# A change to a kernel

A Trainium2 kernel in raw Bass. Each change is traced through the code before it is run; then its result is given, and at the end why.

## The inputs

From the reference program:

~~~python
D_MODEL = 1024
BATCH = 1
SEQ = 256
DEPTH = 1
N_MOD = 6
EPS = 1e-6
GM_CHUNK = 128
GM_HEAD = 128
GM_GROUPS = D_MODEL // GM_HEAD
GM_WIDTH = GM_GROUPS * GM_HEAD
SSM_INNER = 2 * D_MODEL
SSM_HEAD_DIM = 64
SSM_HEADS = SSM_INNER // SSM_HEAD_DIM
SSM_GROUPS = 8
SSM_STATE = 128
SSM_CONV = 4
SSM_CHUNK = 128
CONV_DIM = SSM_INNER + 2 * SSM_GROUPS * SSM_STATE
D_FF = 4 * D_MODEL
IN_SIZES = (GM_WIDTH, GM_WIDTH, SSM_INNER, CONV_DIM, SSM_HEADS, D_MODEL, D_MODEL)
IN_WIDTH = sum(IN_SIZES)
MOBA_HEAD_DIM = 64
MOBA_HEADS = (D_MODEL // 2) // MOBA_HEAD_DIM
MOBA_WIDTH = MOBA_HEADS * MOBA_HEAD_DIM
MOBA_BLOCK = 256
MOBA_TOPK = 3
Q_BLOCK = 128
GLA_HEADS = 4
GLA_VAL_DIM = (D_MODEL // 2) // GLA_HEADS
GLA_KEY_DIM = GLA_VAL_DIM // 2
GLA_VWIDTH = GLA_HEADS * GLA_VAL_DIM
GLA_KWIDTH = GLA_HEADS * GLA_KEY_DIM
GLA_GATE_RANK = 16
GLA_GATE_TAU = 16.0
GLA_CHUNK = 64
MIX_WIDTH = MOBA_WIDTH + GLA_VWIDTH
D_FF_2 = 256 * ((8 * D_MODEL // 3 + 255) // 256)
CONV_WIDTH = 3
def setup_inputs(seed=0):
    out = dict(first_inputs(seed))
    for name, value in second_inputs(seed + 1).items():
        if name != "x":
            out[name + "_2"] = value
    return out
def setup_inputs(seed=0):
    import zlib
    import numpy as np
    out = dict(_drawn_inputs(seed))
    spreads = {}
    factors = {'gm_norm_w': 8.0,
     'gm_bs': 3.605,
     'conv_b': 8.0,
     'd_skip': 5.008,
     'ssm_norm_w': 4.883,
     'attn_norm_g_2': 3.033,
     'b_gate_2': 2.853,
     'gla_norm_g_2': 6.55,
     'ffn_norm_g_2': 3.97,
     'conv_b_2': 4.075,
     'final_norm_g_2': 2.848}
    for name, (base, spread) in spreads.items():
        noise = np.random.default_rng([zlib.crc32(name.encode()), seed]).standard_normal(out[name].shape)
        drawn = base * np.exp(spread * noise) if base else spread * noise
        out[name] = jnp.asarray(drawn.astype(out[name].dtype))
    for name, factor in factors.items():
        out[name] = (out[name] * factor).astype(out[name].dtype)
    return out
~~~

## The kernel

This version passes the check below. Parts that the changes do not touch are left out, as marked.

~~~python
from contextlib import ExitStack, contextmanager
import concourse.bass as bass
from concourse import mybir
ALU = mybir.AluOpType
ACT = mybir.ActivationFunctionType
AX_X = mybir.AxisListType.X
F32 = mybir.dt.float32
F32R = mybir.dt.float32r
U32 = mybir.dt.uint32
P = 128
T = 256
TT = T // P
D = 1024
KT = D // P
EPS = 1e-6
NT = 4
SLOTS = 4
# ... lines 18 to 21 left out
FF_TILES = 32
GLU_TILES = 22
# ... lines 24 to 34 left out
STAGES = [("v", 2, 1), ("u", 2, 1), ("xbc", 8, 1), ("zg", 8, 1), ("gm", 2, 1), ("ssm", 2, 2), ("out", 2, 1),
          ("ff1", 8, 1), ("ff2", 2, 4), ("in2", 6, 1), ("out2", 2, 1), ("up", 11, 1), ("down", 2, 3)]
GROUP, _g = {}, 0
for _name, _c, _n in STAGES:
    GROUP[_name] = _g
    _g += _c * _n
MOD_PAIRS_FIRST = 2
N_MOD_FIRST = MOD_PAIRS_FIRST * KT
N_RAW = _g + 8
EVAC_XBC, EVAC_ZG, EVAC_FF1, EVAC_IN2, EVAC_UP = 4, 12, 20, 27, 33
RES_OUT, RES_FF2, RES_OUT2, RES_DOWN = 0, 8, 16, 24
N_READY = 7
UNITS = 6
SCORE_BANK = [0, 2, 3, 0, 2, 0]
# ... lines 49 to 54 stand in the diff
        return g
    if g <= GROUP["gm"]:
        return GROUP["zg"] + 2 * (g - GROUP["zg"]) - 1
    return 8 + g
class Steps:
    def __init__(self, eng, sem):
        self.eng, self.sem, self.base, self.n = eng, sem, 0, 0
    def __call__(self, ins):
        self.n += 1
        ins.then_inc(self.sem, 1)
        self.eng.wait_ge(self.sem, self.base + self.n)
# ... lines 66 to 72 left out
        self.base, self.n = 0, start + trips * per
# ... lines 74 to 78 left out
def two_blocks(nc, panels, x_t, cols_d, square_d, ws_t, bs_rows, wdt_d, wglr_d, wgu_d, rope_d, levels_d, neg_d, out):
    with ExitStack() as ctx:
        def at(name, kb, shape, dt=F32):
            return nc.alloc_sbuf_tensor_at(name, [P] + shape, dt, offset=16896 + int(kb * 1024))
        def sem(name):
            return ctx.enter_context(nc.semaphore(name))
        raw = at("raw", 0, [SLOTS, 1024])
        w_hi = at("w_hi", 16, [SLOTS, 1024], F32R)
        w_lo = at("w_lo", 32, [SLOTS, 1024], F32R)
        mod_first = at("mod_first", 72, [N_MOD_FIRST, 1024])
        xres = at("xres", 48, [KT, T])
        act_hi = at("act_hi", 56, [KT, T], F32R)
        act_lo = at("act_lo", 64, [KT, T], F32R)
# ... lines 92 to 103 left out
        conv_acc = at("conv_acc", 152, [2, NT, T])
# ... lines 105 to 111 left out
        xdt = at("xdt", 168, [2, T])
        c_in = at("c_in", 172, [HPG, P])
        state = at("state", 174, [T])
        xw = at("xw", 175, [T])
        b_tok = at("b_tok", 201, [P])
# ... lines 117 to 124 stand in the diff
        k_sb = at("k_sb", 76, [4, T])
        mv_sb = at("mv_sb", 80, [TT, 512])
        gqk = at("gqk", 84, [4, T])
        gv_sb = at("gv_sb", 88, [TT, 512])
        gr_sb = at("gr_sb", 92, [4, T])
# ... lines 130 to 137 left out
        rope_c = at("rope_c", 127, [2, NT, T])
        q_rot = at("q_rot", 164, [NT, T])
        k_rot = at("k_rot", 168, [NT, T])
        og_stat = at("og_stat", 200.5, [2, GLA_HEADS * TT])
        mix_hi = at("mix_hi", 136, [KT, T], F32R)
        mix_lo = at("mix_lo", 144, [KT, T], F32R)
        prob = at("prob", 152, [6, 512])
        rr_sb = at("rr_sb", 152, [T])
        r1_sb = at("r1_sb", 135, [T])
# ... lines 147 to 154 stand in the diff
        fconv_acc = at("fconv_acc", 125, [2, NT, T])
        glu_sb = at("glu_sb", 133, [2, 2, T])
        cols = at("cols", 176, [NCOLS])
        square = at("square", 178.25, [4, P])
        ones = at("ones", 180.25, [P])
# ... lines 160 to 162 left out
        modc = at("modc", 182.25, [48])
# ... lines 164 to 187 left out
        upto, after, ident = (square[:, i, :] for i in range(3))
        proj_ps = ctx.enter_context(nc.psum_tensor("proj_ps", [P, 2, NT * T], F32))
        aux = ctx.enter_context(nc.psum_tensor("aux", [P, 4, 512], F32))
        landed = [sem(f"landed_{s}") for s in range(SLOTS)]
# ... lines 192 to 194 left out
        taken = sem("taken")
        used = sem("used")
        evac_act = sem("evac_act")
# ... lines 198 to 219 left out
        S = {n: sem(n) for line in names.values() for n in line.split()}
# ... lines 221 to 226 left out
        def _(sp):
            sp.dma_start(cols[:], cols_d).then_inc(S["cols_in"], 16)
            sp.dma_start(wdt[:], wdt_d).then_inc(S["wdt_in"], 16)
            for j in range(2):
                sp.dma_start(xres[:, 4 * j:4 * j + 4, :], x_t[:, 4 * j:4 * j + 4, :]).then_inc(x_in[j], 16)
            def load_mod(half, rs):
                for r in rs:
                    for a in range(2):
                        dst = mod_first[:, half * KT + 2 * r:half * KT + 2 * r + 2, 512 * a:512 * a + 512]
                        sp.dma_start(dst, panels[(2 * a + half) * SLOTS + r].rearrange("p (k n) -> p k n", k=2)
                                     ).then_inc(mod_in[half * (KT // 2) + r], 16)
            def free(rg, s):
                sp.wait_ge(taken, rg * SLOTS + (s + 1 - SLOTS))
            def load(rg, s):
                free(rg, s)
                sp.dma_start(raw[:, s, :], panels[bass.ds(rg * SLOTS + (N_MOD_FIRST + s), 1)].rearrange("a p n -> p (a n)")
                             ).then_inc(landed[s], 16)
            def load_mod_pair(rg, first, par, s):
# ... lines 245 to 247 left out
                sp.dma_start(raw[:, s, :].rearrange("p (a n) -> p a n", a=2), pair.rearrange("a p n -> p a n")
                             ).then_inc(landed[s], 16)
            def load_first(n):
                if n >= SLOTS:
                    free(n // SLOTS, n % SLOTS)
                sp.dma_start(raw[:, n % SLOTS, :], panels[N_MOD_FIRST + FIRST_ORDER[n]]).then_inc(landed[n % SLOTS], 16)
# ... lines 254 to 262 left out
            first_mod = GROUP["zg"] + 2
            with sp.Fori(2 * N_HALF // SLOTS, first_mod - 1) as i:
                for s in range(SLOTS):
                    load(i, s)
            with sp.Fori(0, 4) as i:
                for par in range(2):
                    for s in range(SLOTS):
# ... lines 270 to 278 stand in the diff
            sp.wait_ge(S["stored"], 4 * 16)
        def need(eng, s, value):
            if not isinstance(value, int) or value > 0:
                eng.wait_ge(s, value)
# ... lines 283 to 287 left out
        def _(pool):
            step = Steps(pool, S["pool_step"])
            pool.wait_ge(landed[3], 16)
            pool.dma_start(square[:], square_d).then_inc(S["early_in"], 16)
            pool.wait_ge(landed[3], 2 * 16)
            for dst, src in ((wst, ws_t), (bs_sb, bs_rows)):
                pool.dma_start(dst[:], src).then_inc(S["sgu_in"], 16)
# ... lines 295 to 298 left out
            def ssd_side(g, par, first=False):
# ... lines 300 to 308 left out
                if not first:
                    pool.wait_ge(S["g2_ok"], g)
                    nc.gpsimd.tensor_tensor(out=g_sq[:, 0], in0=g_sq[:, 0], in1=g_sq[:, 1], op=ALU.add).then_inc(S["gsq_ok"], 1)
# ... lines 312 to 329 left out
            def sum_squares(n, weighted=False):
                for sq, done, summed in ((tmp_b, "sq_done", "sq_sum"), (tmp_a, "sqw_done", "sqw_sum"))[:1 + weighted]:
                    pool.wait_ge(S[done], (KT * n if sq is tmp_b else 0) + 4)
                    step(nc.gpsimd.tensor_tensor(out=sq[:, 0:2], in0=sq[:, 0:2], in1=sq[:, 2:4], op=ALU.add))
                    nc.gpsimd.tensor_tensor(out=sq[:, 0], in0=sq[:, 0], in1=sq[:, 1], op=ALU.add).then_inc(S[summed], 1)
# ... lines 335 to 337 left out
            pool.wait_ge(used, (GROUP["ff2"] + 8) * SLOTS)
# ... lines 339 to 353 left out
        def _(act):
            def split_hi(g, s, rg=None):
                rg = landed_group(g) if rg is None else rg
                act.wait_ge(landed[s], rg * 16 + 16)
                need(act, used, g * SLOTS + (s + 1 - SLOTS))
                nc.scalar.copy(w_hi[:, s, :], raw[:, s, :]).then_inc(hi_done, 1)
            def split_all(g, rg=None):
                for s in range(SLOTS):
                    split_hi(g, s, rg)
            def evac(dst, g, par, func=ACT.Copy):
                act.wait_ge(used, g * SLOTS + SLOTS)
                if not isinstance(g, int):
                    settle(act)
                src = proj_ps[:, par].rearrange("p (n t) -> p n t", n=dst.shape[1])
                if func == ACT.Copy:
                    return nc.scalar.copy(dst, src).then_inc(evac_act, 1)
                return nc.scalar.activation(dst, src, func).then_inc(evac_act, 1)
            def squares(ks, res=None, weight=None):
                for k in ks:
                    if res is None:
                        act.wait_ge(x_in[k // 4], 16)
                    else:
                        act.wait_ge(S["res_ok"], res + k + 1)
                    nc.scalar.activation(tmp_b[:, k], xres[:, k], ACT.Square).then_inc(S["sq_done"], 1)
                    if weight:
                        nc.scalar.activation(tmp_a[:, k], xres[:, k], ACT.Square, scale=weight(k)).then_inc(S["sqw_done"], 1)
            def unscaled_hi(ks, dst, res, scale):
                for k in ks:
                    act.wait_ge(S["res_ok"], res + k + 1)
                    nc.scalar.activation(dst[:, k], xres[:, k], ACT.Identity, bias=zero8[:, 0:1], scale=scale(k)).then_inc(S["pre_hi"], 1)
# ... lines 384 to 393 left out
            def norm_hi(a, shift, beside, ks=range(KT)):
                for k in ks:
                    act.wait_ge(S["nrm_t"], KT * a + k + 1)
                    nc.scalar.activation(act_hi[:, k], tmp_a[:, k], ACT.Identity, bias=shift(k)).then_inc(S["nrm_hi"], 1)
# ... lines 398 to 416 left out
            def evac_v(j):
                act.wait_ge(used, N_HALF + 2 * j + 2)
                nc.scalar.activation(v_sb[:, :, 512 * j:512 * j + 512], proj_ps[:, j].rearrange("p (n t) -> p n t", n=TT),
                                     ACT.Gelu_apprx_tanh).then_inc(evac_act, 1)
# ... lines 421 to 425 left out
            act.wait_ge(evac_act, 2)
# ... lines 427 to 433 left out
            act.wait_ge(used, 2 * N_HALF)
            nc.scalar.activation(u_sb[:, 0:4], aux[:, 2:4].rearrange("p a (n t) -> p (a n) t", n=2), ACT.Gelu_apprx_tanh
                                 ).then_inc(evac_act, 1)
# ... lines 437 to 450 left out
            def conv_silu(c):
                act.wait_ge(S["conv_done"], NT * (c + 1))
                nc.scalar.activation(xbc[:, NT * c:NT * c + NT], conv_acc[:, c % 2], ACT.Silu).then_inc(S["xbc_done"], 1)
            def last_tap(c, acc, w, b, done, src=None):
                for nt in range(NT):
# ... lines 456 to 458 left out
                    if nt % 2:
                        ins.then_inc(evac_act if nt == NT - 1 else done, 1)
            for c in range(8):
# ... lines 462 to 466 left out
                act.wait_ge(used, (GROUP["xbc"] + c) * SLOTS + SLOTS)
# ... lines 468 to 536 left out
            for dst, src in ((rope_sb, rope_d), (level_sb, levels_d), (neg_sb, neg_d), (wgu, wgu_d), (wglr, wglr_d)):
                act.dma_start(dst[:], src).then_inc(S["late_in"], 16)
# ... lines 539 to 553 left out
            for j in range(2):
# ... lines 555 to 558 left out
                nc.scalar.copy(act_hi[:, 4 * j:4 * j + 4], zg[:, 16 + 4 * j:20 + 4 * j]).then_inc(S["mix_h"], 1)
# ... lines 560 to 568 left out
            def ff1_step(c, par):
# ... lines 570 to 573 left out
                nc.scalar.copy(ff_hi[:, bass.ds(c * NT, NT), :], sq_sb[:, par].rearrange("p (n t) -> p n t", n=NT)
                               ).then_inc(S["ffhi_ok"], 1)
            with act.Fori(0, 4) as i:
                ff1_step(i * 2, 0)
                ff1_step(i * 2 + 1, 1)
            final_w = lambda k: col("final_norm_w", k)
            for g in range(4):
                split_all(GROUP["ff2"] + g + 1)
            scale2 = lambda k: small[:, 88 + k:89 + k]
            act.wait_ge(S["late_in"], 80)
            nc.scalar.copy(wglr_hi[:], wglr[:]).then_inc(S["narrow_hi_ok"], 1)
            unscaled_hi(range(4), pre2_hi, RES_FF2, scale2)
# ... lines 586 to 599 stand in the diff
            root(3, stat[:, 3])
            split_hi(i2 + 1, 0)
            row_scale(2, rr_sb[:])
            norm_hi(2, lambda k: zero8[:, k:k + 1], lambda k: split_hi(i2 + 1, (k + 1) // 2) if k in (1, 3, 5) else None)
            def level_exp(e):
# ... lines 605 to 620 left out
            def turn_part(n, x, par, w):
# ... lines 622 to 626 left out
                if n == 3:
                    ins.then_inc(evac_act, 1)
# ... lines 629 to 650 left out
            def moba_high(half):
                act.wait_ge(S["ym_mm"], half + 1)
                nc.scalar.copy(flat(mix_hi[:, 4 + 2 * half:6 + 2 * half]), aux[:, 2 + half]).then_inc(S["ym_h"], 1)
# ... lines 654 to 668 left out
            nc.scalar.activation(og_stat[:, 0], proj_ps[:, 0, 0:GLA_HEADS * TT], ACT.Sqrt, bias=eps[:]).then_inc(S["og_rt"], 1)
# ... lines 670 to 708 left out
            def gate_silu(c):
                act.wait_ge(S["fc_done"], NT * (c + 1))
                nc.scalar.activation(fconv_acc[:, c % 2, 0:2], fconv_acc[:, c % 2, 0:2], ACT.Silu).then_inc(S["fc_silu"], 1)
            def glu_high(c):
                act.wait_ge(S["glu_f"], c + 1)
                nc.scalar.copy(glu_hi[:, 2 * c:2 * c + 2], glu_sb[:, c % 2]).then_inc(S["glu_h"], 1)
# ... lines 715 to 718 left out
            act.wait_ge(used, (up + 2) * SLOTS)
# ... lines 720 to 725 left out
            for c in range(2, 12):
# ... lines 727 to 732 left out
                if c < 11:
                    act.wait_ge(used, (up + c) * SLOTS + SLOTS)
# ... lines 735 to 744 left out
        def _(dve):
            step = Steps(dve, S["dve_step"])
            tt, ts, stt = nc.vector.tensor_tensor, nc.vector.tensor_scalar, nc.vector.scalar_tensor_tensor
            def split_lo(g, s):
                dve.wait_ge(hi_done, g * SLOTS + (s + 1))
                tt(out=w_lo[:, s, :], in0=raw[:, s, :], in1=w_hi[:, s, :].bitcast(F32), op=ALU.subtract).then_inc(taken, 1)
            def split_all(g):
                for s in range(SLOTS):
                    split_lo(g, s)
            def mod_panel(src, k, done, count, first=0):
                c_k = silu_c[:, k:k + 1]
                if k == first:
                    ts(out=mod_acc[:], in0=src, scalar1=c_k, scalar2=0.0, op0=ALU.mult, op1=ALU.add).then_inc(done, 1)
                else:
                    stt(out=mod_acc[:], in0=src, scalar=c_k, in1=mod_acc[:], op0=ALU.mult, op1=ALU.add).then_inc(done, 1)
# ... lines 760 to 766 left out
            def mod_raw_panel(rg, s, k):
                dve.wait_ge(landed[s], rg * 16 + 16)
                mod_panel(raw[:, s], k, taken, rg * SLOTS + (s + 1))
            def mod_first_evac(half):
                dve.wait_ge(S["mod_mm"], half + 1)
                part = lambda ap: ap.rearrange("p (a n) -> p a n", a=2)[:, :, 4 * half:4 * half + 4]
                tt(out=part(modc[:, 0:16]), in0=part(aux[:, 1, 0:16]), in1=part(col("b_mod", 0, 16)),
                   op=ALU.add).then_inc(S["mod_done"], 1)
                dve.wait_ge(S["mod_done"], half + 1)
            def mod_evac(pair):
                dve.wait_ge(S["mod_mm"], pair + (MOD_PAIRS_FIRST + 1))
                tt(out=modc[:, bass.ds(pair * 8 + 16, 8)], in0=aux[:, 3, 0:8], in1=cols[:, bass.ds(pair * 8 + (COL["b_mod"] + 16), 8)],
                   op=ALU.add).then_inc(S["mod_done"], 1)
# ... lines 780 to 782 left out
            def broadcast(n, src, wait=True):
                tt(out=diag[:], in0=spread(ident, 1, TT), in1=spread(src, 2, P), op=ALU.mult).then_inc(S["rs_done"], 1)
# ... lines 785 to 787 left out
            def norm_apply(a, scale, shift, beside, ks=range(KT), rs=rs_ps):
                for pair in ks[::2]:
# ... lines 790 to 792 left out
                    for k in (pair, pair + 1):
                        dve.wait_ge(S["nrm_hi"], KT * a + k + 1)
                        dve.wait_ge(S["nrm_t"], KT * a + k + 1)
                        stt(out=act_lo[:, k], in0=tmp_a[:, k], scalar=shift(k), in1=act_hi[:, k].bitcast(F32),
                            op0=ALU.add, op1=ALU.subtract).then_inc(S["nrm_lo"], 1)
# ... lines 798 to 800 left out
            def unscaled_lo(ks, hi, lo, scale, count):
                for n, k in enumerate(ks):
                    dve.wait_ge(S["pre_hi"], count + k + 1)
                    stt(out=lo[:, k], in0=xres[:, k], scalar=scale(k), in1=hi[:, k].bitcast(F32), op0=ALU.mult,
                        op1=ALU.subtract).then_inc(S["pre_lo"], 1)
            def softplus_lost(e, u, small_part):
                step(stt(out=small_part, in0=u, scalar=1.0, in1=e, op0=ALU.subtract, op1=ALU.subtract))
            def softplus_add(inverse_u, ln, small_part):
                step(stt(out=small_part, in0=small_part, scalar=-1.0, in1=inverse_u, op0=ALU.mult, op1=ALU.mult))
                step(tt(out=ln, in0=ln, in1=small_part, op=ALU.add))
            def add_residual(par, nts, gate=None, j=None):
                for nt in nts:
                    k = 4 * (par if j is None else j) + nt
                    src = proj_ps[:, par, nt * T:nt * T + T]
                    if gate is None:
                        last = tt(out=xres[:, k], in0=xres[:, k], in1=src, op=ALU.add)
                    else:
# ... lines 818 to 823 stand in the diff
            nc.vector.memset(avg_v[:], 1.0 / P).then_inc(S["ready"], 1)
            nc.vector.memset(eps[:], EPS).then_inc(S["ready"], 1)
            nc.vector.memset(warm[:], 0.0).then_inc(S["ready"], 1)
            nc.vector.memset(zero8[:], 0.0).then_inc(S["ready"], 1)
            for n, (name, credit) in enumerate((("seg_mm", 2), ("cum_mm", 1), ("ecum_ok", 1),
# ... lines 829 to 832 left out
            for k in (8, 32):
                step(ts(out=col("b_mod", k, 8), in0=col("b_mod", k, 8), scalar1=1.0, scalar2=None, op0=ALU.add))
# ... lines 835 to 871 left out
            stt(out=dts[:, 4], in0=dts[:, 3], scalar=-1.0, in1=dts[:, 3], op0=ALU.mult, op1=ALU.max).then_inc(S["dt_abs"], 1)
            split_lo(3, 2)
            dve.wait_ge(S["dt_exp"], 1)
            ts(out=dts[:, 6], in0=dts[:, 5], scalar1=1.0, scalar2=None, op0=ALU.add).then_inc(S["dt_u"], 1)
# ... lines 876 to 896 left out
            dve.wait_ge(evac_act, EVAC_XBC)
# ... lines 898 to 906 left out
            def earlier_taps(c, pair, acc, taps, w, first_tap, last_evac, tap_sem, done, src=None):
                tiles = (2 * pair, 2 * pair + 1)
                behind = (c * NT + 2 * pair) * (taps - 2)
                for n, back in enumerate(range(1, taps)):
                    for nt in tiles:
# ... lines 912 to 914 left out
                        elif n == 0:
                            dve.wait_ge(evac_act, last_evac + c + 1)
# ... lines 917 to 973 left out
            def branch_gm(j):
                dve.wait_ge(S["sig_ok"], 1)
                dve.wait_ge(used, (GROUP["gm"] + j + 1) * SLOTS)
                tt(out=zg[:, 16 + 4 * j:20 + 4 * j], in0=zg[:, 16 + 4 * j:20 + 4 * j],
                   in1=proj_ps[:, j].rearrange("p (n t) -> p n t", n=NT), op=ALU.mult).then_inc(evac_dve, 1)
# ... lines 979 to 1001 left out
            for j in range(2):
# ... lines 1003 to 1008 left out
                dve.wait_ge(used, (GROUP["ssm"] + 2 * j + 2) * SLOTS)
                tt(out=gb, in0=gb, in1=proj_ps[:, j].rearrange("p (n t) -> p n t", n=NT), op=ALU.mult).then_inc(evac_dve, 1)
                dve.wait_ge(evac_dve, 3 + j)
                tt(out=ga, in0=ga, in1=gb, op=ALU.add).then_inc(S["mix_f"], 1)
# ... lines 1013 to 1018 left out
            dve.wait_ge(used, (GROUP["out"] + 1) * SLOTS)
            add_residual(0, range(NT), 16)
            dve.wait_ge(S["bank_done"], 1)
# ... lines 1022 to 1024 left out
            dve.wait_ge(used, (GROUP["out"] + 2) * SLOTS)
            add_residual(1, (2, 3), 16)
            split_lo(GROUP["ff1"], 2)
            dve.wait_ge(S["res_ok"], RES_OUT + KT)
            inverse(1, stat[:, 1])
            broadcast(1, stat[:, 1])
            norm_apply(1, lambda k: modc[:, 32 + k:33 + k], lambda k: modc[:, 24 + k:25 + k], ahead(GROUP["ff1"]))
            def ff1_step(c, par):
                split_all(c + (GROUP["ff1"] + 1))
                dve.wait_ge(evac_act, c + (EVAC_FF1 + 1))
                tt(out=sq_sb[:, par], in0=relu_sb[:, par], in1=relu_sb[:, par], op=ALU.mult).then_inc(S["sq_ok"], 1)
                dve.wait_ge(S["ffhi_ok"], c + 1)
                tt(out=ff_lo[:, bass.ds(c * NT, NT), :], in0=sq_sb[:, par].rearrange("p (n t) -> p n t", n=NT),
                   in1=ff_hi[:, bass.ds(c * NT, NT), :].bitcast(F32), op=ALU.subtract).then_inc(S["ff_ok"], 1)
            with dve.Fori(0, 4) as i:
                ff1_step(i * 2, 0)
                ff1_step(i * 2 + 1, 1)
# ... lines 1042 to 1049 stand in the diff
            dve.wait_ge(S["narrow_hi_ok"], 2)
# ... lines 1051 to 1066 stand in the diff
            step(tt(out=stat[:, 3], in0=stat[:, 2], in1=aux[:, 2, TT:2 * TT], op=ALU.mult))
            tt(out=stat[:, 3], in0=stat[:, 3], in1=stat[:, 2], op=ALU.mult).then_inc(S["ratio_ok"], 1)
            inverse(3, stat[:, 1])
            step(tt(out=stat[:, 1], in0=stat[:, 1], in1=stat[:, 2], op=ALU.mult))
            broadcast(2, stat[:, 1], wait=False)
# ... lines 1072 to 1090 left out
            stt(out=gt[:, 0], in0=og[:, 0:2], scalar=-1.0, in1=og[:, 0:2], op0=ALU.mult, op1=ALU.max).then_inc(S["gx_abs"], 1)
            dve.wait_ge(used, (i2 + 1) * SLOTS)
# ... lines 1093 to 1097 left out
            ts(out=gt[:, 2], in0=gt[:, 1], scalar1=1.0, scalar2=None, op0=ALU.add).then_inc(S["gx_u"], 1)
# ... lines 1099 to 1118 left out
            def level_pick(l):
                dve.wait_ge(S["lev_mm"], l + 1)
                bank = 2 * (l % 2)
# ... lines 1122 to 1133 left out
            def rope_cos(w):
                dve.wait_ge(used, (i2 + 2 + w) * SLOTS)
                tt(out=rope_c[:, w], in0=proj_ps[:, 1 - w].rearrange("p (n t) -> p n t", n=NT), in1=spread(rope_sb[:, 0], 1, NT),
                   op=ALU.mult).then_inc(S["cos_ok"], 1)
            def rope_sin(w, x_rot):
                dve.wait_ge(evac_act, EVAC_IN2 + 2 + w)
                step(tt(out=x_rot[:], in0=x_rot[:], in1=spread(rope_sb[:, 1], 1, NT), op=ALU.mult))
            def rope_sum(w, x, x_rot):
                dve.wait_ge(S["cos_ok"], w + 1)
                tt(out=x[:], in0=rope_c[:, w], in1=x_rot[:], op=ALU.add).then_inc(S["rope_ok"], 1)
# ... lines 1144 to 1181 left out
            def moba_low(half):
                dve.wait_ge(S["ym_h"], half + 1)
                tiles = slice(4 + 2 * half, 6 + 2 * half)
# ... lines 1185 to 1229 left out
            dve.wait_ge(used, GROUP["out2"] * SLOTS + 6)
# ... lines 1231 to 1234 left out
            dve.wait_ge(S["bank_done"], 3)
            add_residual(1, (0, 1))
            lo3((2, 3))
            dve.wait_ge(used, GROUP["out2"] * SLOTS + 8)
# ... lines 1239 to 1243 left out
            dve.wait_ge(S["res_ok"], RES_OUT2 + KT)
# ... lines 1245 to 1250 left out
            dve.wait_ge(used, (up + 1) * SLOTS)
# ... lines 1252 to 1257 left out
            def glu_low(c):
                dve.wait_ge(S["glu_h"], c + 1)
                part = slice(2 * c, 2 * c + 2)
                tt(out=glu_lo[:, part, :], in0=glu_sb[:, c % 2], in1=glu_hi[:, part, :].bitcast(F32),
                   op=ALU.subtract).then_inc(S["glu_ok"], 1)
# ... lines 1263 to 1277 left out
            for c in range(2, 12):
                for s in range(SLOTS):
                    if s >= 2:
                        (glu_product, glu_low)[s - 2](c - 1)
                    elif c > 2:
# ... lines 1283 to 1298 stand in the diff
            for k in range(KT):
                last = stt(out=tmp_a[:, k], in0=xres[:, k], scalar=col("final_g", k), in1=rs_ps, op0=ALU.mult, op1=ALU.mult)
                if k % 2:
                    last.then_inc(S["fin_ok"], 1)
        @block.tensor
        def _(pe):
            mm = nc.tensor.matmul
            def panel(g, s, par, x_hi, x_lo, k0=0, first=False, last=False, rg=None, ks=2, release=1, acc=None, nts=range(NT)):
                rg = landed_group(g) if rg is None else rg
                pe.wait_ge(taken, rg * SLOTS + (s + 1))
                for nt in nts:
                    dst = (proj_ps[:, par] if acc is None else acc)[:, nt * T:nt * T + T]
                    for k in range(ks):
                        hi = w_hi[:, s, k * 512 + nt * P:k * 512 + nt * P + P]
                        lo = w_lo[:, s, k * 512 + nt * P:k * 512 + nt * P + P]
                        xh, xl = x_hi[:, k0 + k], x_lo[:, k0 + k]
                        mm(dst, hi, xh, start=first and k == 0 and nt % 2 == 0, stop=False, skip_group_check=True)
                        mm(dst, hi, xl, start=False, stop=False, skip_group_check=True)
                        ins = mm(dst, lo, xh, start=False, stop=last and k == ks - 1, skip_group_check=True)
# ... lines 1318 to 1323 stand in the diff
                ins.then_inc(S["bank_done"], 1)
                for s in slots:
                    panel(g, s, par, x_hi, x_lo, k0(s), s == first, False, release=release(s), nts=(2, 3))
                    if s == slots[-2]:
                        between()
            def keep_clock(n):
                for _ in range(n):
                    mm(aux[:, 0], ones[:], flat(square[:]), start=True, stop=True)
            def chunk(g, par, rg=None, x_ready=None):
                for s in range(SLOTS):
                    if x_ready:
                        pe.wait_ge(x_ready[0], x_ready[1] + 2 * s + 2)
                    panel(g, s, par, act_hi, act_lo, 2 * s, s == 0, s == SLOTS - 1, rg)
            def token_panel(g, s, par, k0, first=False, last=False):
                pe.wait_ge(taken, landed_group(g) * SLOTS + (s + 1))
# ... lines 1339 to 1346 left out
                ins.then_inc(used, 1)
            def mean_square(n, ks, weighted=False):
                for k in ks:
                    for w, (sq, done, summed) in enumerate(((tmp_b, "sq_done", "sq_sum"), (tmp_a, "sqw_done", "sqw_sum"))[:1 + weighted]):
                        if k == 0:
                            pe.wait_ge(S[summed], 1 if w else n)
                        else:
                            pe.wait_ge(S[done], (0 if w else KT * n) + k + 1)
                        for t in range(TT):
                            ins = mm(aux[:, 2, w * TT + t:w * TT + t + 1], sq[:, k, t * P:t * P + P], avg_d[:, 0:1],
                                     start=k + w + t == 0, stop=k == KT - 1, skip_group_check=True)
                if KT - 1 in ks:
                    ins.then_inc(S["ms_mm"], 1)
# ... lines 1360 to 1399 left out
            for half in range(2):
                for n in range(N_HALF):
                    k0, at_n = 4 * half + 2 * (n % 2), N_HALF * half + n
# ... lines 1403 to 1405 left out
                    if n < 2:
                        pe.wait_ge(S["nrm_lo"], k0 + 2)
# ... lines 1408 to 1415 left out
            pe.wait_ge(evac_act, 2)
# ... lines 1417 to 1420 left out
            pe.wait_ge(evac_act, 3)
# ... lines 1422 to 1430 left out
            for c in range(2):
                pe.wait_ge(evac_act, EVAC_XBC - 1 + c)
                chunk(GROUP["xbc"] + c, c)
            with pe.Fori(0, 3) as i:
                for par in range(2):
                    c = i * 2 + (2 + par)
                    pe.wait_ge(S["conv_done"], c * NT - NT)
                    chunk(c + GROUP["xbc"], par, c + landed_group(GROUP["xbc"]))
            zg0 = landed_group(GROUP["zg"])
            pe.wait_ge(S["conv_done"], 7 * NT)
# ... lines 1441 to 1454 left out
            def ssd(g, par, mod, first=False, last=False):
                x_hi, x_lo = (ya_hi, ya_lo) if last else (act_hi, act_lo)
# ... lines 1457 to 1459 left out
                pe.wait_ge(evac_act, g + EVAC_ZG)
# ... lines 1461 to 1505 left out
                if par == 1:
                    pe.wait_ge(taken, g * (2 * SLOTS) + (zg0 + 3) * SLOTS)
                    mod_sum([aux[:, 3, n:n + 1] for n in range(8)])
            pe.wait_ge(S["sums_ok"], 1)
            pe.wait_ge(S["conv_done"], 8 * NT)
# ... lines 1511 to 1515 left out
            pe.wait_ge(evac_act, EVAC_ZG + 8)
# ... lines 1517 to 1524 left out
            for j in range(2):
                pe.wait_ge(evac_dve, j + 1)
                for g in range(2):
                    for s in range(SLOTS):
                        q = (8 * g + 2 * s) // 4
                        pe.wait_ge(S["yb_ok"], q + 1)
                        panel(GROUP["ssm"] + 2 * j + g, s, j, yb_hi, yb_lo, 8 * g + 2 * s, g == 0 and s == 0, g == 1 and s == 3)
            pe.wait_ge(evac_dve, 3)
            for s in range(SLOTS):
# ... lines 1534 to 1541 stand in the diff
            keep_clock(2)
            pe.wait_ge(S["res_ok"], RES_OUT + KT)
            with pe.Fori(0, 4) as i:
                for par in range(2):
# ... lines 1546 to 1561 stand in the diff
                    for half in range(2):
                        panel(g, s, 0, x_hi, x_lo, 2 * s, s == 0, s == SLOTS - 1, release=half, nts=(2 * half, 2 * half + 1))
                        beside(s, half)
            def beside_in2(s, half):
                if (s, half) == (0, 1):
                    mean_square(2, (6, 7), True)
                if (s, half) == (1, 1):
                    row_of(2)
            def beside_up(s, half):
                if (s, half) == (0, 1):
                    mean_square(3, (0, 4, 5))
                if (s, half) == (1, 0):
                    mean_square(3, (6, 7))
# ... lines 1575 to 1581 stand in the diff
                dst = aux[0:16, 0, 0:T]
                mm(dst, wglr_hi[:, k], pre2_hi[:, k], start=k == 0, stop=False)
                mm(dst, wglr_hi[:, k], pre2_lo[:, k], start=False, stop=False)
                ins = mm(dst, wglr_lo[:, k], pre2_hi[:, k], start=False, stop=k == KT - 1)
            ins.then_inc(S["glr_mm"], 1)
            pe.wait_ge(S["res_ok"], RES_FF2 + KT)
            pe.wait_ge(S["nrm_lo"], 2 * KT + 2)
            panel(i2 + 1, 0, 1, act_hi, act_lo, 0, True)
# ... lines 1590 to 1599 left out
            def level_mm(l):
# ... lines 1601 to 1606 left out
                bank = 2 * (l % 2)
# ... lines 1608 to 1619 left out
            for c in range(2):
                if c == 0:
                    pe.wait_ge(evac_dve, 5)
                else:
                    pe.wait_ge(evac_act, EVAC_IN2 + 2)
# ... lines 1625 to 1627 left out
            def unit(w):
# ... lines 1629 to 1662 left out
            def out2_panel(n):
                j, k0 = OUT2_PANELS[n]
                panel(o2 + n // SLOTS, n % SLOTS, j, mix_hi, mix_lo, k0, k0 == 0, k0 == 6)
            pe.wait_ge(evac_act, EVAC_IN2 + 3)
# ... lines 1667 to 1672 left out
            pe.wait_ge(evac_act, EVAC_IN2 + 4)
            token_panel(i2 + 5, 0, 1, 0, True)
            pe.wait_ge(evac_act, EVAC_IN2 + 5)
# ... lines 1676 to 1702 left out
            pe.wait_ge(evac_act, EVAC_IN2 + 6)
# ... lines 1704 to 1721 left out
            by_banks(o2 + 1, (2, 3), 1, mix_hi, mix_lo, lambda s: 2 * s, between=lambda: None)
            pe.wait_ge(S["res_ok"], RES_OUT2 + KT // 2)
            first_chunk(GROUP["up"], pre3_hi, pre3_lo, KT, beside_up)
            pe.wait_ge(S["res_ok"], RES_OUT2 + KT)
            for c in range(1, 3):
                if c == 2:
                    pe.wait_ge(evac_dve, 6)
                chunk(GROUP["up"] + c, c % 2, x_ready=(S["nrm_lo"], 3 * KT))
            with pe.Fori(0, 4) as i:
                for par in (1, 0):
                    c = i * 2 + (4 - par)
# ... lines 1733 to 1751 stand in the diff
            row_of(5)
def kernel(**inputs):
    import numpy as np
    import concourse.bacc as bacc
    from concourse.bass_utils import run_bass_kernel_spmd
# ... lines 1757 to 1770 left out
    half = GLU_TILES * P
# ... lines 1772 to 1774 left out
    down = np.concatenate([w["w_ffn_down_2"][0], np.zeros((256, D), np.float32)], 0)
# ... lines 1776 to 1780 left out
    def tiles(v):
# ... lines 1782 to 1812 left out
        "panels": stream, "x_t": by_row_tile(w["x"][0].T), "cols": table, "square": square,
# ... lines 1814 to 1824 left out
~~~

## The check

Each version is built for the chip and then run in the instruction-level simulator with its race detector on. The run must end, and the outputs must be finite and agree with the reference within bounds. A version can fail by a data race, a semaphore race, a deadlock, NaN or inf, wrong values, a read of memory that it has not written, or a refusal by the build. The simulator fills memory that was never written with NaN and refuses most reads of bytes that still belong to an earlier tile. The race detector takes semaphore waits and drains, with what follows from them, as order. Queue order serves between TensorE's matmuls and transposes, except in the row-tile case below; on another engine it does not order a compute instruction's write after an earlier compute instruction's read, whatever the distance. It also counts as data races, when nothing orders them, two engines on one PSUM bank and 32-partition quadrant, reads included; two matmuls from different row tiles of one tiling mode into one bank and quadrant; and two Pool instructions in which different Q7 cores both read or both write the same 16 partitions, the cores being counted from each operand's start partition. A wait on an engine's compute instruction covers its earlier compute instructions. Most reads of SBUF or PSUM bytes last written under another tensor's name are refused, padding included.

## Change 1, to the kernel above

~~~diff
--- before.py
+++ after.py
@@ -49,6 +49,8 @@
 FIRST_ORDER = [0, 1, 4, 5, 8, 9, 2, 3, 6, 7, 10, 11]
 PE_MOD = 2
 N_HALF = 6
+FF2_UNIT = [(h, kk) for h in range(2) for kk in range(8)]
+DOWN_UNIT = [(0, 0), (0, 1), (0, 2), (0, 3), (1, 0), (1, 1), 8, 9, 10, (1, 2), (1, 3), 11]
 OUT2_PANELS = [(0, 0), (0, 2), (1, 0), (1, 2), (0, 4), (0, 6), (1, 4), (1, 6)]
 def landed_group(g):
     if g <= GROUP["zg"]:
@@ -117,8 +119,8 @@
         cbm = at("cbm", 201.5, [2, P])
         tmp_a = at("tmp_a", 160, [KT, T])
         tmp_b = at("tmp_b", 168, [KT, T])
-        ff_hi = at("ff_hi", 72, [FF_TILES, T], F32R)
-        ff_lo = at("ff_lo", 104, [FF_TILES, T], F32R)
+        ff_pair = at("ff_pair", 72, [2, FF_TILES, T], F32R)
+        ff_hi, ff_lo = ff_pair[:, 0], ff_pair[:, 1]
         relu_sb = at("relu_sb", 136, [2, NT * T])
         sq_sb = at("sq_sb", 144, [2, NT * T])
         q_sb = at("q_sb", 72, [4, T])
@@ -147,8 +149,8 @@
         pre2_hi = at("pre2_hi", 136, [KT, T], F32R)
         pre2_lo = at("pre2_lo", 144, [KT, T], F32R)
         prob_t = at("prob_t", 164, [6, 512])
-        glu_hi = at("glu_hi", 72, [GLU_TILES, T], F32R)
-        glu_lo = at("glu_lo", 94, [GLU_TILES, T], F32R)
+        glu_pair = at("glu_pair", 72, [2, GLU_TILES, T], F32R)
+        glu_hi, glu_lo = glu_pair[:, 0], glu_pair[:, 1]
         pre3_hi = at("pre3_hi", 94, [KT, T], F32R)
         pre3_lo = at("pre3_lo", 102, [KT, T], F32R)
         up0 = at("up0", 110, [NT, T])
@@ -270,9 +272,30 @@
                         load(i * 4 + (first_mod - 1 + 2 * par), s)
                     for s in range(SLOTS):
                         load_mod_pair(i * 4 + (first_mod + 2 * par), i * 4 + first_mod, par, s)
-            with sp.Fori(first_mod + 15, N_RAW) as i:
+            def load_unit(rg, s, base, h, kk):
+                free(rg, s)
+                at_n = base * SLOTS + N_MOD_FIRST + 4 * (kk // 2)
+                four = panels[at_n:at_n + 4, :, 512 * (kk % 2) + 256 * h:512 * (kk % 2) + 256 * h + 256]
+                sp.dma_start(raw[:, s, :].rearrange("p (k n) -> p k n", k=4), four.rearrange("k p n -> p k n")
+                             ).then_inc(landed[s], 16)
+            ff2, down = landed_group(GROUP["ff2"]), landed_group(GROUP["down"])
+            with sp.Fori(first_mod + 15, ff2) as i:
                 for s in range(SLOTS):
                     load(i, s)
+            for j in range(2):
+                for m, (h, kk) in enumerate(FF2_UNIT):
+                    load_unit(ff2 + 4 * j + m // SLOTS, m % SLOTS, ff2 + 4 * j, h, kk)
+            with sp.Fori(ff2 + 8, down) as i:
+                for s in range(SLOTS):
+                    load(i, s)
+            for j in range(2):
+                for m, unit in enumerate(DOWN_UNIT):
+                    rg, s = down + 3 * j + m // SLOTS, m % SLOTS
+                    if isinstance(unit, tuple):
+                        load_unit(rg, s, down + 3 * j, *unit)
+                    else:
+                        free(rg, s)
+                        sp.dma_start(raw[:, s, :], panels[(down + 3 * j) * SLOTS + N_MOD_FIRST + unit]).then_inc(landed[s], 16)
             for q in range(4):
                 sp.wait_ge(S["fin_ok"], q + 1)
                 sp.dma_start(out[:, 2 * q:2 * q + 2, :], tmp_a[:, 2 * q:2 * q + 2, :]).then_inc(S["stored"], 16)
@@ -586,14 +609,17 @@
             squares(range(4), RES_FF2, final_w)
             for g in range(4, 7):
                 split_all(GROUP["ff2"] + g + 1)
+                if g == 5:
+                    unscaled_hi((4, 5), pre2_hi, RES_FF2, scale2)
+                    squares((4, 5), RES_FF2, final_w)
             root_table()
-            unscaled_hi((4, 5), pre2_hi, RES_FF2, scale2)
-            squares((4, 5), RES_FF2, final_w)
+            unscaled_hi((6,), pre2_hi, RES_FF2, scale2)
+            squares((6,), RES_FF2, final_w)
             i2 = GROUP["in2"]
             for s in range(SLOTS - 1):
                 split_hi(i2, s)
-            squares((6, 7), RES_FF2, final_w)
-            unscaled_hi((6, 7), pre2_hi, RES_FF2, scale2)
+            squares((7,), RES_FF2, final_w)
+            unscaled_hi((7,), pre2_hi, RES_FF2, scale2)
             split_hi(i2, 3)
             root(2)
             act.wait_ge(S["ratio_ok"], 1)
@@ -818,6 +844,19 @@
                         last = stt(out=xres[:, k], in0=src, scalar=modc[:, gate + k:gate + k + 1], in1=xres[:, k],
                                    op0=ALU.mult, op1=ALU.add)
                     last.then_inc(S["res_ok"], 1)
+            def add_unit(par, ks, gate=None):
+                for half in range(2):
+                    for k in ks:
+                        src = proj_ps[:, par, (2 * (k % 2) + half) * T:(2 * (k % 2) + half) * T + T]
+                        if gate is None:
+                            last = tt(out=xres[:, k], in0=xres[:, k], in1=src, op=ALU.add)
+                        else:
+                            last = stt(out=xres[:, k], in0=src, scalar=modc[:, gate + k:gate + k + 1], in1=xres[:, k],
+                                       op0=ALU.mult, op1=ALU.add)
+                        if half:
+                            last.then_inc(S["res_ok"], 1)
+                    if not half:
+                        step(last)
             nc.vector.memset(ones[:], 1.0).then_inc(S["ready"], 1)
             nc.vector.memset(avg_d[:], 1.0 / D).then_inc(S["ready"], 1)
             nc.vector.memset(avg_g[:], 1.0 / 256).then_inc(S["ready"], 1)
@@ -1042,8 +1081,9 @@
             step(tt(out=small[:, 88:96], in0=col("final_norm_w", 0, KT), in1=col("attn_g", 0, KT), op=ALU.mult))
             for g in range(4):
                 split_all(GROUP["ff2"] + g + 1)
-            dve.wait_ge(used, (GROUP["ff2"] + 4) * SLOTS)
-            add_residual(0, range(NT), 40)
+                if g % 2:
+                    dve.wait_ge(used, (GROUP["ff2"] + g + 1) * SLOTS)
+                    add_unit(g // 2, (g - 1, g), 40)
             def lo2(ks):
                 unscaled_lo(ks, pre2_hi, pre2_lo, lambda k: small[:, 88 + k:89 + k], 0)
             lo2(range(4))
@@ -1051,16 +1091,20 @@
             tt(out=wglr_lo[:], in0=wglr[:], in1=wglr_hi[:].bitcast(F32), op=ALU.subtract).then_inc(S["narrow_ok"], 1)
             for g in range(4, 7):
                 split_all(GROUP["ff2"] + g + 1)
+                if g == 5:
+                    dve.wait_ge(used, (GROUP["ff2"] + 6) * SLOTS)
+                    add_unit(0, (4, 5), 40)
+                    lo2((4, 5))
             i2 = GROUP["in2"]
             dve.wait_ge(S["bank_done"], 2)
-            add_residual(1, (0, 1), 40)
+            add_unit(1, (6,), 40)
+            lo2((6,))
             split_lo(i2, 0)
-            lo2((4, 5))
             split_lo(i2, 1)
             dve.wait_ge(used, (GROUP["ff2"] + 8) * SLOTS)
-            add_residual(1, (2, 3), 40)
+            add_unit(1, (7,), 40)
             split_lo(i2, 2)
-            lo2((6, 7))
+            lo2((7,))
             split_lo(i2, 3)
             dve.wait_ge(S["res_ok"], RES_FF2 + KT)
             inverse(2, stat[:, 2])
@@ -1283,16 +1327,23 @@
                         fconv_taps(c - 1, s)
                     if c > 2 or s >= 2:
                         split_lo(up + c + 1, s)
-            for g in range(1, 3):
-                split_all(GROUP["down"] + g + 1)
-            dve.wait_ge(used, (GROUP["down"] + 3) * SLOTS)
-            add_residual(1, range(NT), j=0)
+            down = GROUP["down"]
+            split_all(down + 2)
+            split_lo(down + 3, 0)
+            dve.wait_ge(used, (down + 2) * SLOTS + 1)
+            add_unit(1, (0, 1))
+            for s in range(1, SLOTS):
+                split_lo(down + 3, s)
+            dve.wait_ge(used, (down + 3) * SLOTS)
+            add_unit(0, (2, 3))
             for g in range(3, 5):
-                split_all(GROUP["down"] + g + 1)
+                split_all(down + g + 1)
+            dve.wait_ge(used, (down + 5) * SLOTS + 1)
+            add_unit(1, (4, 5))
             dve.wait_ge(S["bank_done"], 4)
-            add_residual(0, (0, 1), j=1)
-            dve.wait_ge(used, (GROUP["down"] + 6) * SLOTS)
-            add_residual(0, (2, 3), j=1)
+            add_unit(0, (6,))
+            dve.wait_ge(used, (down + 6) * SLOTS)
+            add_unit(0, (7,))
             dve.wait_ge(S["res_ok"], RES_DOWN + KT)
             inverse(5, stat[:, 1])
             broadcast(5, stat[:, 1])
@@ -1318,6 +1369,27 @@
                 if release:
                     ins.then_inc(used, release)
                 return ins
+            def first_k(kk):
+                return 8 * (kk // 2) + kk % 2
+            def unit_panel(g, s, par, x_hi, x_pair, k0, ks, first=False, release=1, tiles=(0, 1), at_tile=0):
+                pe.wait_ge(taken, landed_group(g) * SLOTS + (s + 1))
+                for tile in tiles:
+                    bank = proj_ps[:, par, tile * 512:tile * 512 + 512]
+                    for k in range(ks):
+                        n, k_at = k * 1024 // ks + (at_tile + tile) * P, k0 + k * ks // 2
+                        hi, lo = w_hi[:, s, n:n + P], w_lo[:, s, n:n + P]
+                        mm(bank.rearrange("p (a t) -> p a t", a=2), hi, x_pair[:, :, k_at], start=first and k == 0, stop=False,
+                           skip_group_check=True)
+                        ins = mm(bank[:, T:2 * T], lo, x_hi[:, k_at], start=False, stop=False, skip_group_check=True)
+                if release:
+                    ins.then_inc(used, release)
+                return ins
+            def by_tiles(g, slots, par, x_hi, x_pair, k0, release=lambda s: 1):
+                for s in slots:
+                    ins = unit_panel(g, s, par, x_hi, x_pair, k0(s), 4, release=0, tiles=(0,))
+                ins.then_inc(S["bank_done"], 1)
+                for s in slots:
+                    unit_panel(g, s, par, x_hi, x_pair, k0(s), 4, release=release(s), tiles=(1,))
             def by_banks(g, slots, par, x_hi, x_lo, k0, first=None, between=None, release=lambda s: 1):
                 for s in slots:
                     ins = panel(g, s, par, x_hi, x_lo, k0(s), s == first, False, release=0, nts=(0, 1))
@@ -1534,8 +1606,8 @@
                 pe.wait_ge(S["mix_ok"], s // 2 + 1)
                 panel(GROUP["out"], s, 0, act_hi, act_lo, 2 * s, s == 0, s == 3)
             pe.wait_ge(evac_dve, 4)
-            by_banks(GROUP["out"] + 1, range(SLOTS), 1, act_hi, act_lo, lambda s: 2 * s, 0, lambda: mean_square(1, (0, 4, 5)))
-            keep_clock(1)
+            by_banks(GROUP["out"] + 1, range(SLOTS), 1, act_hi, act_lo, lambda s: 2 * s, 0, lambda: None)
+            mean_square(1, (0, 4, 5))
             mean_square(1, (6, 7))
             keep_clock(1)
             row_of(1)
@@ -1546,16 +1618,19 @@
                     c = i * 2 + par
                     pe.wait_ge(evac_act, c + (EVAC_FF1 - 1))
                     chunk(c + GROUP["ff1"], par, c + landed_group(GROUP["ff1"]), (S["nrm_lo"], KT))
-            for j in range(2):
-                pe.wait_ge(evac_act, EVAC_FF1 + 7 + j)
-                for g in range(4 - j):
-                    for s in range(SLOTS):
-                        pe.wait_ge(S["ff_ok"], (8 * g + 2 * s) // 4 + 1)
-                        panel(GROUP["ff2"] + 4 * j + g, s, j, ff_hi, ff_lo, 8 * g + 2 * s, g == 0 and s == 0, g == 3 and s == 3)
-                        if (j, g, s) == (1, 1, 0):
-                            mean_square(2, (0,), True)
-            by_banks(GROUP["ff2"] + 7, range(SLOTS), 1, ff_hi, ff_lo, lambda s: 24 + 2 * s,
-                     between=lambda: mean_square(2, (4, 5), True))
+            for u in range(4):
+                if u < 2:
+                    pe.wait_ge(evac_act, EVAC_FF1 + 7 + u)
+                else:
+                    pe.wait_ge(S["res_ok"], RES_FF2 + 2 * u - 2)
+                for kk in range(8 - 4 * (u == 3)):
+                    pe.wait_ge(S["ff_ok"], 2 * (kk // 2) + 2)
+                    unit_panel(GROUP["ff2"] + 2 * u + kk // SLOTS, kk % SLOTS, u % 2, ff_hi, ff_pair, first_k(kk), 4, kk == 0)
+                    if (u, kk) == (2, 3):
+                        mean_square(2, (0,), True)
+                    if (u, kk) == (3, 2):
+                        mean_square(2, (4, 5), True)
+            by_tiles(GROUP["ff2"] + 7, range(SLOTS), 1, ff_hi, ff_pair, lambda s: first_k(4 + s))
             def first_chunk(g, x_hi, x_lo, count, beside):
                 for s in range(SLOTS):
                     pe.wait_ge(S["pre_lo"], count + 2 * s + 2)
@@ -1575,7 +1650,7 @@
                 if (s, half) == (2, 0):
                     row_of(4)
             i2 = GROUP["in2"]
-            pe.wait_ge(S["res_ok"], RES_FF2 + KT // 2)
+            pe.wait_ge(S["res_ok"], RES_FF2 + 6)
             first_chunk(i2, pre2_hi, pre2_lo, 0, beside_in2)
             pe.wait_ge(S["narrow_ok"], 2)
             for k in range(KT):
@@ -1733,19 +1808,23 @@
                     pe.wait_ge(S["fc_done"], c * NT - NT)
                     chunk(c + GROUP["up"], par, c + landed_group(GROUP["up"]))
             for j in range(2):
-                par = (j + 1) % 2
-                pe.wait_ge(S["fc_done"], (10 + j) * NT)
-                for g in range(3 - j):
-                    for s in range(SLOTS):
-                        n = g * SLOTS + s
-                        if n == 11:
-                            continue
-                        pe.wait_ge(S["glu_ok"], n + 1)
-                        panel(GROUP["down"] + 3 * j + g, s, par, glu_hi, glu_lo, 2 * n, n == 0, n == 10, release=1 + (n == 10))
-                        if (j, n) == (1, 4):
-                            mean_square(4, (0,))
-            by_banks(GROUP["down"] + 5, range(3), 0, glu_hi, glu_lo, lambda s: 16 + 2 * s,
-                     between=lambda: mean_square(4, (4, 5)), release=lambda s: 1 + (s == 2))
+                for m, unit in enumerate(DOWN_UNIT[:11 - 2 * j]):
+                    g, s = GROUP["down"] + 3 * j + m // SLOTS, m % SLOTS
+                    if m in (0, 4):
+                        h = m // 4
+                        pe.wait_ge(*((S["res_ok"], RES_DOWN + 2 + 2 * h) if j else (S["fc_done"], (10 + h) * NT)))
+                    if isinstance(unit, tuple):
+                        h, kk = unit
+                        pe.wait_ge(S["glu_ok"], 4 * (kk // 2) + 4)
+                        unit_panel(g, s, 1 - h, glu_hi, glu_pair, first_k(kk), 4, kk == 0, release=1 + (m == 10))
+                    else:
+                        pe.wait_ge(S["glu_ok"], unit + 1)
+                        for h in range(2):
+                            unit_panel(g, s, 1 - h, glu_hi, glu_pair, 2 * unit, 2, release=h, at_tile=2 * h)
+                    if (j, m) == (1, 6):
+                        mean_square(4, (0,))
+            by_tiles(GROUP["down"] + 5, (1, 2), 0, glu_hi, glu_pair, lambda s: first_k(1 + s), release=lambda s: s)
+            mean_square(4, (4, 5))
             keep_clock(1)
             mean_square(4, (6, 7))
             keep_clock(1)
~~~

### Trace

1. The hunks in order.
- Constants: `FF2_UNIT`, `DOWN_UNIT`.
- SBUF: `ff_pair` and `glu_pair` at 72, with hi and lo as views.
- SP: `load_unit` gathers quarter columns of four panels into `raw[:, s]`; the loader loop is split in four.
- ACT: order of `unscaled_hi`, `squares` and splits for k = 4..7 in ff2.
- DVE: `add_unit`; the ff2 tail and down tail; waits on `used`, `bank_done`; increments of `res_ok`.
- PE: `first_k`, `unit_panel`, `by_tiles`; `mean_square(1, (0, 4, 5))` moved, one `keep_clock` gone; ff2 and down loops rewritten; in2 entry wait becomes `RES_FF2 + 6`.

2. Group numbers: v 0, u 2, xbc 4, zg 12, gm 20, ssm 22, out 26, ff1 28, ff2 36, in2 44, out2 50, up 52, down 63, `_g` = 69. `landed_group` adds 8: ff2 44, in2 52, down 71, `N_RAW` 77. The new loader runs 29..43, then 44..51 by units, 52..70, then 71..76. Each raw group is loaded once, in order, with the same `free` and one +16 per slot.

3. Space. `ff_pair` takes 2·32·256·4 B = 64 KiB, 72..136, ending where `relu_sb` starts. `glu_pair` takes 44 KiB, 72..116. Addresses of both halves equal the old ones (104 and 94), so the overlaps with `pre3_hi`, `pre3_lo` and `up0` are unchanged. All printed writes go through the views, hence the same name as the reads `x_pair[:, :, k_at]`.

4. Does the gathered data match its multiplication? For ff2 unit (h, kk), the panels are 4·(kk//2)+i, columns 512·(kk%2)+256h. Panel q holds k tiles 2q and 2q+1, so the tiles are 8·(kk//2)+2i+kk%2. `first_k(kk)` is 8·(kk//2)+kk%2 and `k_at` adds k·4//2 = 2k. For kk=3: first 9, then 11, 13, 15; the panels are 4..7, second half, giving 9, 11, 13, 15. Weight column n = 256k + 128·tile fits the `(k n)` layout. Eight units cover 32 tiles.

5. The down plan: kk 0..3 cover panels 0..7 (tiles 0..15), and 8, 9, 10 cover tiles 16..21. With ks=2, n = 512k + (2h+tile)·128 and `k_at` = 2·unit + k, the ordinary layout. At m=6..8 both h=0 (par 1) and h=1 (par 0) are fed. Both started earlier, at m=0 and m=4. Tiles (1,2), (1,3) follow at m=9, 10; slot 11 is padding. Complete.

6. PSUM operand. One tile owns one 512-column bank; the output `p a t` is 2·256 fp32 = 2 KiB, within the one-bank limit the Trainium skill's PSUM page gives. Columns 0..255 get hi·xh; 256..511 get hi·xl plus lo·xh. `start=first and k == 0` fires once per tile bank and overwrites all 512 columns, so no other open group loses its bits. `add_unit` reads (2·(k%2)+half)·T for both halves, which adds all three products. The moving read is a partition dim plus two free dims, 512 elements, also legal.

7. Is xres safe across the two half additions? Half 0 ends in `step(last)`, a wait on the second tile's instruction that covers the first. Only half 1 increments `res_ok`, once per k, so a reader sees both additions. Each instruction carries one increment.

8. ff2 waits on PE. u=0 waits `evac_act` 27, the evacuation of ff1 c=6; u=1 waits 28, c=7. u=2 writes par 0 after `res_ok` 10, meaning k 0, 1 were added; u=3 writes par 1 after 12. in2 writes par 0 after 14, k 4, 5 of u=2. `ff_ok` 2·(kk//2)+2 means ff1 steps through tile 8·(kk//2)+7: kk=6 needs 8, the last step. DVE reaches that before splitting group ff2+1, so no cycle.

9. DVE in ff2. g=1: splits group 38, waits `used` 38·4 = 152 (u=0 done), adds k 0, 1 from par 0. g=3: waits 160, adds 2, 3 from par 1. PE needs for u=0 only groups 36, 37, split earlier. Group 38's high split needs slots of group 37 released, which PE gives without waiting on DVE's addition. g=5: group 42 split, `used` 168, add 4, 5 from par 0.

10. Could the early `mean_square` stall PE in a ring? At (2,3) it needs `sq_sum`, hence ACT `squares(range(4))`, hence `res_ok` 12, produced after u=1. At (3,2) it needs `squares((4, 5))`, issued by ACT after group 42's split and before 43's; those need `res_ok` 14, produced after u=2. DVE's `lo2((4, 5))` needs `pre_hi` 6, which ACT issues before the squares. No ring.

11. The ff2 tail. `by_tiles` runs tile 0 over slots of group 43, increments `bank_done` to 2 (out gave 1), then tile 1. DVE adds k=6 from tile 0's bank while PE writes the other bank; no collision. ACT: `unscaled_hi((6,))`, `squares((6,))`, splits of in2 slots 0..2, then k=7. DVE: `lo2((6,))`, in2 splits 0 and 1, `used` 176, k=7, split 2, `lo2((7,))`, split 3. ACT's split 2 needs a release from pass two, which needs nothing of ACT. `pre_hi` rises in k order, as `unscaled_lo` expects.

12. Down, j=0. m=0 waits `fc_done` 40 (up c=9, par 1 read); m=4 waits 44 (c=10, par 0). `glu_ok` 4 covers tiles 0..7, 8 covers 0..15, then 9, 10, 11. Is 8 at m=2 too early in DVE's order? `glu_low(7)` is issued at c=8, while group 63 is split at c=10. The convolution taps of chunk 10 come at c=11, needing chunk 10 and the release of group 63 slots, which m=0..3 give without `fc_done` 44. The printed lines close it.

13. `used` in down: after m=8 it is 63·4+9 = 261 = (down+2)·4+1, which DVE awaits before adding 0, 1 from par 1. Its prior `split_lo(down + 3, 0)` needs ACT's slot wait 261 too, met by the same m=8. m=10 releases 2, reaching 264, and DVE adds 2, 3 from par 0. j=1: m=0 waits `res_ok` +2, m=4 waits +4. m=8 gives 273 = (down+5)·4+1; k 4, 5. `by_tiles` on slots 1, 2 uses first_k(2), first_k(3) and releases 1 and 2, ending at 276. `bank_done` reaches 4 there (out2 gave 3).

14. ACT's down squares stand in left-out lines. An order with k 0..3 squared before group down+3 is wholly split could matter: DVE's added (2,3) needs slots 1..3 of that group. The old DVE split group down+3 fully before any addition, so the passing ACT must split it before the squares. That question closes.

15. The out stage: `mean_square(1, (0, 4, 5))` now follows both banks' passes; its inputs come from additions after `bank_done` 1, so later is only slower. The removed `keep_clock` result feeds nothing shown.

16. Weighing: no fault is found. The riskiest access is PE overwriting the two reused projection halves between units; `pe.wait_ge(S["res_ok"], RES_FF2 + 2 * u - 2)` and the down form with `RES_DOWN + 2 + 2 * h` close it. What remains is the unseen ACT tail. The forecast is a pass.

Verdict before the run: it passes the check (chance of passing: 87 in 100).

### Result

The version passed the check. It also gave the right result on a Trainium2 chip.

## Why change 1 passed

A near version read memory that it had not written, or went out of bounds:

~~~text
RuntimeError: Attempt to read data for sbuf tensor ff_pair_86 (id: 43) accessed memory that's potentially conflicting with
  - ff_hi_84 (line 84, 
~~~

From that version to this one:

~~~diff
--- before.py
+++ after.py
@@ -120,7 +120,6 @@
         tmp_a = at("tmp_a", 160, [KT, T])
         tmp_b = at("tmp_b", 168, [KT, T])
-        ff_hi = at("ff_hi", 72, [FF_TILES, T], F32R)
-        ff_lo = at("ff_lo", 104, [FF_TILES, T], F32R)
         ff_pair = at("ff_pair", 72, [2, FF_TILES, T], F32R)
+        ff_hi, ff_lo = ff_pair[:, 0], ff_pair[:, 1]
         relu_sb = at("relu_sb", 136, [2, NT * T])
         sq_sb = at("sq_sb", 144, [2, NT * T])
@@ -151,7 +150,6 @@
         pre2_lo = at("pre2_lo", 144, [KT, T], F32R)
         prob_t = at("prob_t", 164, [6, 512])
-        glu_hi = at("glu_hi", 72, [GLU_TILES, T], F32R)
-        glu_lo = at("glu_lo", 94, [GLU_TILES, T], F32R)
         glu_pair = at("glu_pair", 72, [2, GLU_TILES, T], F32R)
+        glu_hi, glu_lo = glu_pair[:, 0], glu_pair[:, 1]
         pre3_hi = at("pre3_hi", 94, [KT, T], F32R)
         pre3_lo = at("pre3_lo", 102, [KT, T], F32R)
~~~

The riskiest point is the new moving operand `x_pair[:, :, k_at]`. It reads a high tile and a low tile in one access, so one tensor must span both. The high and low values are written by ACT and DVE through `ff_hi`, `ff_lo`, `glu_hi` and `glu_lo`.

The deciding rule is in the check and the message: most reads of bytes last written under another tensor's name are refused. The line `ff_hi, ff_lo = ff_pair[:, 0], ff_pair[:, 1]` and its `glu_pair` twin make every write one under the pair's name.

In the near version `ff_hi` and `ff_lo` were separate allocations at 72 and 104 beside `ff_pair` at 72. The message names both sides: a read of `ff_pair_86` conflicting with `ff_hi_84`. The addresses were identical, so only the name differed. The `glu` form was not reached in that run, but its lines have the same fault. A chip run of the near version is not run.

The arithmetic also holds. `load_unit` brings tiles `first_k(kk) + 2k`. Each bank takes hi·hi in columns 0..255 and the two cross products in 256..511, and `add_unit` adds both halves. Each unit's start in a projection half waits on `evac_act` or `res_ok` in ff2, and on `fc_done` or `res_ok` in down.

The trace in hindsight. The forecast was right. Step 3 decided it: the writes go through the views, "hence the same name as the reads", which is exactly what the near version lacked. Steps 4 to 7 close the layout and the sums, steps 8 to 13 the waits.

Step 15 is false in "its inputs come from additions after `bank_done` 1". The k=0 input is the sum over tiles 0..3, which come from `add_residual(0, range(NT), 16)`, issued before `dve.wait_ge(S["bank_done"], 1)`; only 4 and 5 come after. Step 7 overstates in "Each instruction carries one increment": with two tiles, the first instruction of half 0 carries none, and the `step(last)` wait covers it.

Step 14 rested on left-out ACT lines, inferred from the old DVE order; the pass settles that doubt in the simulator, and the chip run gave the right result.

To carry over. When a change reads two existing buffers through one wider access, check that the old names are views of the new tensor and not further allocations at the same address, since the checker refuses most reads of bytes last written under another name.
